# A change to a kernel

A Trainium2 kernel in Tile. Each change is traced through the code before it is run; then its result is given, and at the end why.

## The inputs

From the reference program:

~~~python
D_MODEL = 1024
BATCH = 1
SEQ = 1024
DEPTH = 2
GRID_W = 64
CTX_LEN = 256
N_HEADS_A = 4
DH_A = 64
DV_A = 2 * DH_A
WIDTH_A = N_HEADS_A * DV_A
N_HEADS_B = 4
DK_B = 64
DV_B = 64
WIDTH_BK = N_HEADS_B * DK_B
WIDTH_B = N_HEADS_B * DV_B
FN_GROUPS = 4
FN_GROUP_DIM = 64
WIDTH_C = FN_GROUPS * FN_GROUP_DIM
MIX_WIDTH = WIDTH_A + WIDTH_B + WIDTH_C
PROJ_SIZES = (WIDTH_A, WIDTH_A, WIDTH_A, WIDTH_BK, WIDTH_BK, WIDTH_BK, WIDTH_B, WIDTH_B, WIDTH_C)
PROJ_WIDTH = 3 * WIDTH_A + 3 * WIDTH_BK + 2 * WIDTH_B + WIDTH_C
D_FF = 2816
CONV_W = 3
Q_BLOCK = 128
CHUNK = 64
ROPE_BASE = 10000.0
EPS = 1e-6
kernel_name = 'hybrid_diffattn_hgrn2_fnet_convffn_dit'
_drawn_inputs = setup_inputs
def setup_inputs(seed: int = 0) -> dict:
    key = jax.random.key(seed)
    ks = jax.random.split(key, 20)
    f32 = jnp.float32
    def nrm(k, shape, s):
        return s * jax.random.normal(k, shape, f32)
    return {
        'x': nrm(ks[0], (BATCH, SEQ, D_MODEL), 1.0),
        'c': nrm(ks[1], (BATCH, D_MODEL), 1.0),
        'ctx': nrm(ks[2], (BATCH, CTX_LEN, D_MODEL), 1.0),
        'c_ctx': nrm(ks[3], (D_MODEL,), 1.0),
        'w_ada': nrm(ks[4], (DEPTH, D_MODEL, 6 * D_MODEL), 0.5 * D_MODEL ** -0.5),
        'b_ada': nrm(ks[5], (DEPTH, 6 * D_MODEL), 0.02),
        'norm1_w': 1.0 + nrm(ks[6], (DEPTH, D_MODEL), 0.05),
        'norm2_w': 1.0 + nrm(ks[7], (DEPTH, D_MODEL), 0.05),
        'w_in': nrm(ks[8], (DEPTH, D_MODEL, PROJ_WIDTH), D_MODEL ** -0.5),
        'lam_qk': nrm(ks[9], (DEPTH, 4, DH_A), 0.1),
        'subln_w': 1.0 + nrm(ks[10], (DEPTH, DV_A), 0.05),
        'lb_param': nrm(ks[11], (DEPTH, 2, WIDTH_BK), 0.5),
        'hgrn_norm_w': 1.0 + nrm(ks[12], (DEPTH, DV_B), 0.05),
        'w_fnet': nrm(ks[13], (DEPTH, WIDTH_C, WIDTH_C), WIDTH_C ** -0.5),
        'w_out': nrm(ks[14], (DEPTH, MIX_WIDTH, D_MODEL), MIX_WIDTH ** -0.5),
        'w_up': nrm(ks[15], (DEPTH, D_MODEL, 2 * D_FF), D_MODEL ** -0.5),
        'conv_w': jnp.array([0.0, 1.0, 0.0], f32)[None, :, None] + nrm(ks[16], (DEPTH, CONV_W, 2 * D_FF), 0.2),
        'conv_b': nrm(ks[17], (DEPTH, 2 * D_FF), 0.02),
        'w_down': nrm(ks[18], (DEPTH, D_FF, D_MODEL), D_FF ** -0.5),
        'final_norm_w': 1.0 + nrm(ks[19], (D_MODEL,), 0.05),
    }
def setup_inputs(seed=0):
    import zlib
    import numpy as np
    out = dict(_drawn_inputs(seed))
    spreads = {}
    factors = {'norm1_w': 2.907,
     'lam_qk': 8.0,
     'subln_w': 4.249,
     'hgrn_norm_w': 8.0,
     'conv_b': 6.539,
     'norm2_w': 4.65}
    for name, (base, spread) in spreads.items():
        noise = np.random.default_rng([zlib.crc32(name.encode()), seed]).standard_normal(out[name].shape)
        drawn = base * np.exp(spread * noise) if base else spread * noise
        out[name] = __import__('jax').numpy.asarray(drawn.astype(out[name].dtype))
    for name, factor in factors.items():
        out[name] = (out[name] * factor).astype(out[name].dtype)
    return out
~~~

## The kernel

This version passes the check below. Parts that the changes do not touch are left out, as marked.

~~~python
import math
from contextlib import ExitStack
import concourse.bass as bass
import concourse.tile as tile
from concourse import mybir
from concourse._compat import with_exitstack
F32 = mybir.dt.float32
F32R = mybir.dt.float32r
AF = mybir.ActivationFunctionType
ALU = mybir.AluOpType
AX = mybir.AxisListType
PSUM = bass.MemoryType.PSUM
P = 128
D = 1024
KD = D // P
CTX = 256
LAT = 1024
T = CTX + LAT
DEPTH = 2
NH = 4
DH = 64
CH = 64
NLEV = 7
SG = 256
EB, AHEAD, PC = 2, 1, 1
DFF = 2816
NF = DFF // P
EPS = 1e-6
LAT_CH = [(256, 512), (768, 512)]
CTX_CH = [(0, 256)]
SM = {}
_n = 0
for _l in range(DEPTH):
    for _name, _w in (("b_ada", 48), ("n1", 8), ("n2", 8), ("cw", 132), ("cb", 44), ("sub", 1), ("hg", 1), ("lb", 4)):
        SM[_name, _l] = _n
        _n += _w
SM["fin"] = _n
SM["c"] = _n + 8
NSM = _n + 24
CST = {}
# ... lines 41 to 44 left out
NCST = _n
ROPE_ORDER = [*range(0, 16), *range(32, 48), *range(16, 32), *range(48, 64)]
W_TILES = [*range(8), *range(12, 18), *range(20, 24)]
WT = {n: i for i, n in enumerate(W_TILES)}
def segs(chunks):
    return [(t0 + a, SG) for t0, n in chunks for a in range(0, n, SG)]
def cap(t, off, *dims):
    a = t[:, :] if len(t.shape) == 2 else t
    return bass.AP(a.tensor, a.offset + off, [list(a.ap[0])] + [list(d) for d in dims])
@with_exitstack
def backbone(ctx: ExitStack, tc: tile.TileContext, xt, cvec, wada, wada0, win, winv, wout, wup, wdown, wfn,
             small, lam4, cst, rope, dft, chm, out, dbg=None):
    nc = tc.nc
    V, S, G, PE, DMA = nc.vector, nc.scalar, nc.gpsimd, nc.tensor, nc.sync
    cp = ctx.enter_context(tc.tile_pool(name="const", bufs=1))
    wp = ctx.enter_context(tc.tile_pool(name="w", bufs=3))
    dp = ctx.enter_context(tc.tile_pool(name="dram", bufs=1, space=bass.MemoryType.DRAM))
    cs = cp.tile([P, NCST], F32, name="cs")
    sm = cp.tile([P, NSM], F32, name="sm")
    DMA.dma_start(out=sm, in_=small)
    DMA.dma_start(out=cs, in_=cst)
    def C(name):
        o, w = CST[name]
        return cs[:, o:o + w]
    ident, ones, bdiag = C("id"), C("ones"), C("bd")
    eps_t = cp.tile([P, 1], F32, name="eps_t")
    V.memset(eps_t, EPS)
    one_t = cp.tile([P, 1], F32, name="one_t")
    V.memset(one_t, 1.0)
    vd = [dp.tile([3, T, 256], F32, name=f"vd{l}") for l in range(DEPTH)]
    pj = [dp.tile([NH, 2, P, T], F32, name=f"pj{l}") for l in range(DEPTH)]
    ud = [dp.tile([2, P, T], F32, name=f"ud{l}") for l in range(DEPTH)]
    mgd = [dp.tile([8, P, T], F32, name=f"mgd{l}") for l in range(DEPTH)]
    xsd = dp.tile([KD, P, T], F32, name="xsd")
    csd = dp.tile([2, D], F32, name="csd")
    mod = [[cp.tile([P, 48], F32, name=f"mod{l}_{s}") for s in range(2)] for l in range(DEPTH)]
    scl = [[cp.tile([P, 16], F32, name=f"scl{l}_{s}") for s in range(2)] for l in range(DEPTH)]
    nlam = cp.tile([P, DEPTH], F32, name="nlam")
    subw = cp.tile([P, DEPTH], F32, name="subw")
    lbt = cp.tile([P, 3, 4], F32, name="lbt")
    def mark(label):
        if dbg is not None:
            dbg(label)
    def modcol(l, s, part, k):
        return mod[l][s][:, part * 8 + k: part * 8 + k + 1]
    def load_w(src, n=1024):
        raw = wp.tile([P, 1024], F32, tag="wr", bufs=2, name="wr")
        DMA.dma_start(out=raw[:, :n], in_=src)
        hi = wp.tile([P, 1024], F32R, tag="wh", name="wh")
        S.copy(out=hi[:, :n], in_=raw[:, :n])
        lo = wp.tile([P, 1024], F32R, tag="wl", bufs=2, name="wl")
        G.tensor_tensor(out=lo[:, :n], in0=raw[:, :n], in1=hi[:, :n], op=ALU.subtract)
        return hi, lo
    def terms3(kw):
        first, second = [], []
        for w, c, h in kw:
            first += [(w[0][:, c:c + P], h[0]), (w[0][:, c:c + P], h[1])]
            second.append((w[1][:, c:c + P], h[0]))
        return first + second
    def ada_tiles(pool, l, s, tiles, cb, eng_of, bufs=2):
        for n in tiles:
            raw = pool.tile([P, D], F32, tag="adaw", bufs=bufs, name="adaw")
            DMA.dma_start(out=raw, in_=wada[l, n])
            for si in s:
                acc = mod[l][si][:, n:n + 1]
                junk = pool.tile([P, D], F32, tag="adaj", bufs=1, name="adaj")
                if eng_of() is V:
                    V.scalar_tensor_tensor(out=junk, in0=raw, scalar=1.0, in1=cb[si], op0=ALU.mult, op1=ALU.mult, accum_out=acc)
                else:
                    G.tensor_tensor(out=junk, in0=raw, in1=cb[si], op=ALU.mult)
                    S.activation(out=junk, in_=junk, func=AF.Copy, accum_out=acc)
    def ada_start(pool, psp):
        row = pool.tile([2, D], F32, tag="crow", bufs=1, name="crow")
        DMA.dma_start(out=row, in_=cvec)
        S.activation(out=row, in_=row, func=AF.Silu)
        DMA.dma_start(out=csd, in_=row)
        ct = pool.tile([P, KD, 2], F32, tag="ct", bufs=1, name="ct")
        silu = S.activation(out=ct, in_=sm[:, SM["c"]:SM["c"] + 16].rearrange("p (k s) -> p k s", s=2), func=AF.Silu)
        with tc.issue_after(silu.ins):
            S.preload_act_table_set("natural_log_exp_and_others")
        for i in range(12):
            n0 = (i // 2) * 2 + (i % 2) * 8 if i < 8 else 2 * i
            w = pool.tile([P, KD, 256], F32, tag="adaw", bufs=3, name="adaw")
            DMA.dma_start(out=w, in_=wada0[i])
            ps = psp.tile([P, 2, 2], F32, tag="ada", bufs=2, name="adap")
            for j in range(2):
                for k in range(KD):
                    PE.matmul(ps[:, j, :], lhsT=w[:, k, j * P:(j + 1) * P], rhs=ct[:, k, :], start=(k == 0), stop=(k == KD - 1))
            o = SM["b_ada", 0] + n0
            for s in range(2):
                V.tensor_tensor(out=mod[0][s][:, n0:n0 + 2], in0=ps[:, :, s], in1=sm[:, o:o + 2], op=ALU.add)
                if i < 8 and i % 2:
                    mod_scale(0, s, 0, n0 - 8, n0 - 6)
    def load_c(pool, n):
        cb = []
        for s in range(n):
            t = pool.tile([P, D], F32, tag=f"cb{s}", bufs=1, name="cb")
            DMA.dma_start(out=t, in_=csd[s].partition_broadcast(P))
            cb.append(t)
        return cb
    def mod_bias(l, s, n0, n1):
        o = SM["b_ada", l]
        V.tensor_tensor(out=mod[l][s][:, n0:n1], in0=mod[l][s][:, n0:n1], in1=sm[:, o + n0:o + n1], op=ALU.add)
    def mod_scale(l, s, which, k0=0, k1=KD):
        o = SM["n1" if which == 0 else "n2", l]
        part = 1 if which == 0 else 4
        V.scalar_tensor_tensor(out=scl[l][s][:, which * 8 + k0:which * 8 + k1], in0=mod[l][s][:, part * 8 + k0:part * 8 + k1],
                               scalar=1.0, in1=sm[:, o + k0:o + k1], op0=ALU.add, op1=ALU.mult)
    def ranges(with_ctx):
        return [(256, 1024, 0)] + ([(0, 256, 1)] if with_ctx else [])
    class Rstd:
        def __init__(self, with_ctx, acc, tmp):
            self.lo = 0 if with_ctx else CTX
            self.with_ctx, self.acc, self.tmp, self.n = with_ctx, acc, tmp, 0
        def add(self, x, chunks=None):
            r = slice(self.lo, T)
            if self.n == 0:
                S.activation(out=self.acc[:, r], in_=x[:, r], func=AF.Square)
            else:
                sq = self.tmp()
                S.activation(out=sq[:, r], in_=x[:, r], func=AF.Square)
                V.tensor_tensor(out=self.acc[:, r], in0=self.acc[:, r], in1=sq[:, r], op=ALU.add)
            self.n += 1
        def finish(self, psp, tags=("gl", "gc"), nbuf=(3, 2)):
            acc = self.acc
            pl = psp.tile([P, 1024], F32, tag=tags[0], bufs=nbuf[0], name="ssl")
            for i, (t0, n) in enumerate(LAT_CH):
                PE.matmul(pl[:, i * 512:i * 512 + n], lhsT=ones, rhs=acc[:, t0:t0 + n], start=True, stop=True)
            if self.with_ctx:
                pc = psp.tile([P, 256], F32, tag=tags[1], bufs=nbuf[1], name="ssc")
                PE.matmul(pc, lhsT=ones, rhs=acc[:, 0:256], start=True, stop=True)
            for t0, n, s in ranges(self.with_ctx):
                S.activation(out=acc[:, t0:t0 + n], in_=(pl if s == 0 else pc), func=AF.Ln, scale=1.0 / D, bias=eps_t)
                S.activation(out=acc[:, t0:t0 + n], in_=acc[:, t0:t0 + n], func=AF.Exp, scale=-0.5)
            return acc
    def modulated(xs, rs, l, which, with_ctx, tmp, hp):
        lo = 0 if with_ctx else CTX
        hs = []
        for k in range(KD):
            t = tmp()
            hh = hp.tile([P, T], F32R, tag=f"hh{k}", name="hh")
            hl = hp.tile([P, T], F32R, tag=f"hl{k}", name="hl")
# ... lines 187 to 201 left out
    def mixers(l, hs, hpool, xsrc, ada):
        last = l == DEPTH - 1
# ... lines 204 to 206 left out
        epool = tc.tile_pool(name=f"stage{l}", bufs=2, side="right")
        ep = epool.__enter__()
        with tc.tile_pool(name=f"psg{l}", bufs=3, space=PSUM) as psg:
            def gemm(nt, chunks, evac):
                w = load_w(win[l, nt])
                for t0, n in chunks:
                    ps = psg.tile([P, 512], F32, tag="g", name="g")
                    for i, (a, b) in enumerate(terms3([(w, k * P, hs[k]) for k in range(KD)])):
                        PE.matmul(ps[:, :n], lhsT=a, rhs=b[:, t0:t0 + n], start=(i == 0), stop=(i == 3 * KD - 1))
                    evac(ps[:, :n], t0, n)
            def gemm_v(j):
# ... lines 218 to 224 left out
                for i in range(T // P):
                    ps = psg.tile([P, 512], F32, tag="g", name="gv")
                    for m, (_, a, b) in enumerate(terms):
                        PE.matmul(ps[:, :256], lhsT=a[:, i * P:(i + 1) * P], rhs=b, start=(m == 0), stop=(m == len(terms) - 1))
                    st = ep.tile([P, 512], F32, tag="st", name="st")
                    S.copy(out=st[:, :256], in_=ps[:, :256])
                    DMA.dma_start(out=vd[l][j, i * P:(i + 1) * P, :], in_=st[:, :256])
            def spill(dst):
                def f(ps, t0, n):
                    st = ep.tile([P, 512], F32, tag="st", name="st")
                    S.copy(out=st[:, :n], in_=ps)
                    DMA.dma_start(out=dst[:, t0:t0 + n], in_=st[:, :n])
                return f
            def head(h):
                gemm(4 + h, both, spill(pj[l][h, 0]))
                gemm(h, qch, spill(pj[l][h, 1]))
            with tc.tile_pool(name=f"psx{l}", bufs=5, space=PSUM) as psx:
                with tc.tile_pool(name=f"hgrn{l}", bufs=1, side="right") as gp:
# ... lines 243 to 254 left out
                zpools = [tc.tile_pool(name=f"za{l}", bufs=1, side="right")]
                zps = [zpools[0].__enter__()]
                rpool = tc.tile_pool(name=f"rope{l}", bufs=2, side="right")
                rpp = rpool.__enter__()
                zls = {}
                def ztiles(i):
                    zl = zps[i].tile([P, 2, T], F32R, tag="zl", name="zl")
                    V.memset(zl[64:128, 0, :].bitcast(F32), 0.0)
                    V.memset(zl[0:64, 1, :].bitcast(F32), 0.0)
                    zls[i] = zl
                rows = (slice(0, 64), slice(64, 128))
                def late(h):
                    zk = zps[h % 2].tile([P, 2, T], F32R, tag="zk", name="zk")
                    zq = zps[h % 2].tile([P, 2, T], F32R, tag="zq", name="zq")
                    zl = zls[h % 2]
                    for isq in range(2):
                        for t0, n in (qch if isq else CTX_CH + LAT_CH):
                            cs_ = slice(t0, t0 + n)
                            raw = rpp.tile([P, 512], F32, tag="raw", bufs=1, name="raw")
                            DMA.dma_start(out=raw[:, :n], in_=pj[l][h, isq, :, cs_])
                            if t0 >= CTX:
                                rp = rpp.tile([P, 2, 512], F32, tag="rp", bufs=1, name="rp")
                                DMA.dma_start(out=rp, in_=rope[:, :, t0 - CTX:t0 - CTX + n])
                                rot = rpp.tile([P, 512], F32, tag="rot", bufs=1, name="rot")
# ... lines 279 to 283 left out
                            hi = rpp.tile([P, 512], F32R, tag="hi", bufs=1, name="hi")
                            lw = rpp.tile([P, 512], F32R, tag="lw", bufs=1, name="lw")
                            scale = DH ** -0.5 if isq else 1.0
                            S.activation(out=hi[:, :n], in_=raw[:, :n], func=AF.Copy, scale=scale)
                            V.scalar_tensor_tensor(out=lw[:, :n], in0=raw[:, :n], scalar=scale, in1=hi[:, :n], op0=ALU.mult, op1=ALU.subtract)
                            for c in range(2):
                                r, ro = rows[c], rows[1 - c]
                                to = [(zq, r, hi), (zq, ro, hi), (zl, r, lw)] if isq else [(zk, r, hi), (zk, ro, lw)]
                                for z, rr, part in to:
                                    DMA.dma_start(out=z[rr, c, cs_].bitcast(F32), in_=part[r, :n].bitcast(F32))
                    return zk, zq, zl
                mark("fnet")
                with tc.tile_pool(name=f"fnet{l}", bufs=1, side="right") as fp:
                    fnet(l, fp, psx, not last)
                    mark("fill2")
                    ztiles(0)
                    zs = [late(0)]
                    head(3)
                    gemm_v(1)
                hpool.__exit__(None, None, None)
        zpools.append(tc.tile_pool(name=f"zb{l}", bufs=1, side="right"))
        zps.append(zpools[1].__enter__())
        ztiles(1)
        MA = (4, 5, 6)
        with tc.tile_pool(name=f"mga{l}", bufs=len(MA), side="left") as mga:
            with tc.tile_pool(name=f"att{l}", bufs=2, side="left") as ap, tc.tile_pool(name=f"psa{l}", bufs=2, space=PSUM) as pst:
                mark("att")
                attention(l, ap, zs, lambda h: zs.append(late(h)), pst)
                mark("mga")
                ms = load_merge(l, MA, mga, last)
            zpools[1].__exit__(None, None, None)
            rpool.__exit__(None, None, None)
            zpools[0].__exit__(None, None, None)
            epool.__exit__(None, None, None)
            xpool = tc.tile_pool(name=f"x{l + 1}", bufs=1, side="right")
            xp = xpool.__enter__()
            xs = [xp.tile([P, T], F32, tag=f"x{k}", name="xs") for k in range(KD)]
            mark("wout")
            MB = (7, 0, 1, 2, 3)
            npool = tc.tile_pool(name=f"ns{l}", bufs=1, side="right")
            np_ = npool.__enter__()
            norm = Rstd(not last, np_.tile([P, T], F32, tag="acc", name="acc"), lambda: np_.tile([P, T], F32, tag="sq", bufs=2, name="sq"))
            with tc.tile_pool(name=f"mgb{l}", bufs=len(MB), side="left") as mgb, tc.tile_pool(name=f"psw{l}", bufs=8, space=PSUM) as psg:
                with tc.tile_pool(name=f"ada{l}", bufs=1, side="left") as pre:
                    if last:
                        ada(pre, 0)
                    ms += load_merge(l, MB, mgb, last)
                    wout_all(l, xs, ms, psg, xsrc, last, norm)
                    mark("ada")
                    ada(pre, 1)
        return xs, xpool, norm, npool
    def load_merge(l, ks, mgp, last):
        ms = []
        for k in ks:
            mh = mgp.tile([P, T], F32R, tag="mh", name="mh")
            ml = mgp.tile([P, T], F32R, tag="ml", name="ml")
            for t0, n in LAT_CH + ([] if last else CTX_CH):
                raw = mgp.tile([P, 512], F32, tag="mraw", bufs=2, name="mraw")
                DMA.dma_start(out=raw[:, :n], in_=mgd[l][k, :, t0:t0 + n])
                S.copy(out=mh[:, t0:t0 + n], in_=raw[:, :n])
                G.tensor_tensor(out=ml[:, t0:t0 + n], in0=raw[:, :n], in1=mh[:, t0:t0 + n], op=ALU.subtract)
            ms.append((k, (mh, ml)))
        return ms
    def wout_all(l, xs, ms, psg, xsrc, last, norm):
        lo = 256 if last else 0
        for d in range(KD):
            DMA.dma_start(out=xs[d][:, lo:], in_=xsrc[d][:, lo:])
            w = load_w(wout[l, d])
            for t0, n in LAT_CH + ([] if last else CTX_CH):
                ps = psg.tile([P, 512], F32, tag="g", name="g")
                for i, (a, b) in enumerate(terms3([(w, k * P, m) for k, m in ms])):
                    PE.matmul(ps[:, :n], lhsT=a, rhs=b[:, t0:t0 + n], start=(i == 0), stop=(i == 3 * KD - 1))
                V.scalar_tensor_tensor(out=xs[d][:, t0:t0 + n], in0=ps[:, :n], scalar=modcol(l, 0 if t0 else 1, 2, d), in1=xs[d][:, t0:t0 + n],
                                       op0=ALU.mult, op1=ALU.add)
            norm.add(xs[d])
    def logsig(gp, ps, n, want_m):
        w = gp.tile([P, 512], F32, tag="w", bufs=2, name="w")
        S.activation(out=w[:, :n], in_=ps, func=AF.Abs)
        S.activation(out=w[:, :n], in_=w[:, :n], func=AF.Exp, scale=-1.0)
        S.activation(out=w[:, :n], in_=w[:, :n], func=AF.Ln, bias=one_t)
        g = gp.tile([P, 512], F32, tag="g", bufs=2, name="g")
        V.scalar_tensor_tensor(out=g[:, :n], in0=ps, scalar=0.0, in1=w[:, :n], op0=ALU.min, op1=ALU.subtract)
        if want_m:
            V.scalar_tensor_tensor(out=w[:, :n], in0=ps, scalar=0.0, in1=w[:, :n], op0=ALU.max, op1=ALU.add)
        return g, w
    def hgrn_pair(l, p, gp, psx, gemm, gemm_v, both, qch):
        last = l == DEPTH - 1
        NCK = T // CH
        kk = gp.tile([P, 2, T], F32, tag="kk", name="kk")
        uw = gp.tile([P, 2, T], F32, tag="uw", name="uw")
        tb = gp.tile([P, 2, NCK], F32, tag="tb", name="tb")
        q = gp.tile([P, T], F32, tag="q", name="q")
        vt = gp.tile([P, T // P, P], F32, tag="vt", name="vt")
        ds = gp.tile([P, 2, NCK, CH], F32, tag="ds", name="ds")
# ... lines 378 to 398 left out
        def qev(ps, t0, n):
            S.copy(out=q[:, t0:t0 + n], in_=ps)
        def gev(ps, t0, n):
            g, _ = logsig(gp, ps, n, False)
            S.activation(out=g[:, :n], in_=g[:, :n], func=AF.Exp)
            V.tensor_tensor(out=g[:, :n], in0=ps, in1=g[:, :n], op=ALU.mult)
            DMA.dma_start(out=mgd[l][4 + p, :, t0:t0 + n], in_=g[:, :n])
# ... lines 406 to 413 left out
        for t0, n in segs(both):
            g0, ng = t0 // P, n // P
            kt = gp.tile([P, 2, SG], F32, tag="A", bufs=2, name="kt")
# ... lines 417 to 423 left out
            for g in range(0, ng, 2):
                tp = psx.tile([P, 2, 2, P], F32, tag="x", name="tp")
# ... lines 426 to 428 left out
                ts = gp.tile([P, 2, 2, P], F32, tag="kts", bufs=2, name="kts")
                S.copy(out=ts, in_=tp)
                kts.append(ts)
            dps = [psx.tile([P, 4, 2, CH], F32, tag="x", name="dps") for _ in range(2)]
# ... lines 433 to 442 left out
        dec = gp.tile([P, 2, NCK], F32, tag="dec", name="dec")
        S.activation(out=dec, in_=tb, func=AF.Exp)
# ... lines 445 to 450 left out
        before = [{orders[d][i]: orders[d][i - 1] for i in range(1, NCK)} for d in range(2)]
        qp = gp.tile([P, 2, 2, SG], F32, tag="qp", name="qp")
        V.memset(qp[0:64, :, 1, :], 0.0)
        V.memset(qp[64:128, :, 0, :], 0.0)
        for t0, n in segs(qch):
            g0, ng, c0, nk = t0 // P, n // P, t0 // CH, n // CH
            e2 = gp.tile([P, 2, SG], F32, tag="A", bufs=2, name="e2")
# ... lines 458 to 468 left out
            for lev in range(NLEV):
                A = gp.tile([P, SG], F32, tag=f"LA{lev}", bufs=1, name="LA")
                if lev < NLEV - 1:
                    m = 1 << lev
                    nb = n // (2 * m)
                    B = gp.tile([P, SG], F32, tag=f"LB{lev}", bufs=1, name="LB")
                    E = gp.tile([P, 2, SG], F32, tag="E", bufs=2, name="E")
# ... lines 476 to 491 left out
            for g in range(ng):
                for h in range(2):
                    sp = psx.tile([P, NLEV, CH], F32, tag="x", name="sp")
# ... lines 495 to 499 left out
                    mk = gp.tile([P, NLEV, CH], F32, tag="mk", bufs=2, name="mk")
                    V.tensor_tensor(out=mk, in0=sp, in1=C("mask").rearrange("p (l t) -> p l t", t=CH), op=ALU.mult)
                    sc = gp.tile([P, CH], F32, tag="sc", bufs=4, name="sc")
                    V.tensor_reduce(out=sc, in_=mk.rearrange("p l t -> p t l"), axis=AX.X, op=ALU.add)
                    scs[g, h] = sc
            o = gp.tile([P, SG], F32, tag="o", bufs=1, name="o")
            for g in range(ng):
                for j in range(2):
                    c = c0 + 2 * g + j
                    ops = psx.tile([P, CH], F32, tag="x", name="ops")
# ... lines 510 to 519 left out
            sq = gp.tile([P, SG], F32, tag="sq", bufs=1, name="sq")
            S.activation(out=sq[:, :n], in_=o[:, :n], func=AF.Square)
            ss = psx.tile([P, 512], F32, tag="x", name="ss")
# ... lines 523 to 526 left out
            gt = gp.tile([P, SG], F32, tag="gt", bufs=1, name="gt")
            DMA.dma_start(out=gt[:, :n], in_=mgd[l][4 + p, :, t0:t0 + n])
            V.scalar_tensor_tensor(out=o[:, :n], in0=o[:, :n], scalar=sm[:, hw:hw + 1], in1=gt[:, :n], op0=ALU.mult, op1=ALU.mult)
            rec = gp.tile([P, SG], F32, tag="rec", bufs=1, name="rec")
            V.tensor_tensor(out=rec[:, :n], in0=o[:, :n], in1=sq[:, :n], op=ALU.mult)
            DMA.dma_start(out=mgd[l][4 + p, :, t0:t0 + n], in_=rec[:, :n])
    def fnet(l, fp, psx, with_ctx):
        wf = fp.tile([P, 2, 256], F32, name="wf")
        DMA.dma_start(out=wf, in_=wfn[l])
        cm = fp.tile([P, 2, 2, P], F32, name="cm")
        DMA.dma_start(out=cm, in_=chm)
        alt = fp.tile([P, 512], F32, name="alt")
        DMA.dma_start(out=alt, in_=dft[2, 0, :, 0, :])
        for t0, L, s in ranges(with_ctx):
            H = L // 2
            nl = H // P
            dm = fp.tile([P, 2, 4, 512], F32, tag="dm", name="dm")
# ... lines 544 to 547 left out
            for i in range(2):
                u = fp.tile([P, 1024], F32, tag="u", name="u")
                DMA.dma_start(out=u[:, :L], in_=ud[l][i, :, t0:t0 + L])
                ue = fp.tile([P, 512], F32, tag="ue", bufs=2, name="ue")
                uo = fp.tile([P, 512], F32, tag="uo", name="uo")
# ... lines 553 to 557 left out
                ve = fp.tile([P, 4, 2, P], F32, tag="ve", name="ve")
                for lt in range(0, nl, 2):
                    n2 = min(2, nl - lt)
                    vp = psx.tile([P, 2, 2, P], F32, tag="x", name="vp")
# ... lines 562 to 566 left out
                u2 = fp.tile([P, 2], F32, tag="u2", bufs=2, name="u2")
                V.tensor_copy(out=u2[:, 0:1], in_=u[:, H:H + 1])
                junk = fp.tile([P, 512], F32, tag="ue", bufs=2, name="junk")
# ... lines 570 to 572 left out
                sp = psx.tile([P, 2], F32, tag="x", name="sp2")
                PE.matmul(sp, lhsT=cm[:, s, 0, :], rhs=u2, start=True, stop=True)
                s2 = fp.tile([P, 2], F32, tag="s2", bufs=2, name="s2")
                V.tensor_copy(out=s2, in_=sp)
                pq = [psx.tile([P, 512], F32, tag="x", name="pq") for _ in range(2)]
# ... lines 578 to 580 left out
                pt = fp.tile([P, 512], F32, tag="ue", bufs=2, name="pt")
                V.scalar_tensor_tensor(out=pt[:, :H], in0=alt[:, :H], scalar=s2[:, 0:1], in1=pq[0][:, :H], op0=ALU.mult, op1=ALU.add)
                y = fp.tile([P, 1024], F32, tag="y", bufs=2, name="y")
# ... lines 584 to 587 left out
            for nt in range(2):
                for c0 in range(0, L, 512):
                    n = min(512, L)
                    fps = psx.tile([P, 512], F32, tag="x", name="fps")
                    for i in range(2):
                        PE.matmul(fps[:, :n], lhsT=wf[:, i, nt * P:(nt + 1) * P], rhs=ys[i][:, c0:c0 + n], start=(i == 0), stop=(i == 1))
                    fo = fp.tile([P, 512], F32, tag="ue", bufs=2, name="fo")
                    S.copy(out=fo[:, :n], in_=fps[:, :n])
                    DMA.dma_start(out=mgd[l][6 + nt, :, t0 + c0:t0 + c0 + n], in_=fo[:, :n])
    def attention(l, ap, zs, more, pst):
        last = l == DEPTH - 1
        q0 = 256 if last else 0
        def prep(h):
            if len(zs) == h:
                more(h)
            zk, zq, zl = zs[h]
            vt = ap.tile([P, T // P, P], F32, tag="vt", name="vt")
            DMA.dma_start(out=vt, in_=vd[l][h // 2, :, h % 2 * P:(h % 2 + 1) * P].rearrange("(g p) v -> p g v", p=P))
            oh = ap.tile([P, 10, P], F32, tag="oh", name="oh")
            st = ap.tile([P, 4, 10], F32, tag="st", name="st")
            heads[h] = {"zk": zk, "zq": zq, "zl": zl, "vt": vt, "oh": oh, "st": st}
        def post(h):
# ... lines 610 to 616 left out
            for b0 in range(a, b, 4):
                nb = min(4, b - b0)
                tp = pst.tile([P, 512], F32, tag="t", name="tp")
                for j in range(nb):
                    PE.transpose(tp[:, j * P:(j + 1) * P], oh[:, b0 + j, :], ident)
                mo = ap.tile([P, 512], F32, tag="mo", name="mo")
                S.activation(out=mo[:, :nb * P], in_=tp[:, :nb * P], func=AF.Copy, scale=subw[:, l:l + 1])
                DMA.dma_start(out=mgd[l][h, :, b0 * P:(b0 + nb) * P], in_=mo[:, :nb * P])
        def scores(h, qt):
# ... lines 626 to 630 left out
            mx = ap.tile([P, 6], F32, tag="mx", bufs=4, name="mx")
            for c in range(2):
                sp = pst.tile([P, 1536], F32, tag="s", name="sp")
# ... lines 634 to 639 left out
                e = ap.tile([P, T], F32, tag=f"e{c}", bufs=EB, name="e")
# ... lines 641 to 643 left out
        def values(h, qt, nk, mx, es_):
# ... lines 645 to 653 left out
            at = ap.tile([P, 10, P], F32, tag="at", name="at")
            for b in range(0, nk // P, 4):
                nb = min(4, nk // P - b)
                tp = pst.tile([P, 512], F32, tag="t", name="tp")
# ... lines 658 to 660 left out
            op = pst.tile([P, P], F32, tag="t", name="op")
            for j in range(nk // P):
                PE.matmul(op, lhsT=at[:, j, :], rhs=vt[:, j, :], start=(j == 0), stop=(j == nk // P - 1))
            V.tensor_copy(out=oh[:, qt, :], in_=op)
            jk = ap.tile([P, P], F32, tag="jk", name="jk")
            S.activation(out=jk, in_=op, func=AF.Square, accum_out=st[:, 2, qt:qt + 1])
        heads = {}
        qts = list(range(q0 // P, 10))
# ... lines 669 to 671 left out
        def finish():
            h, qt, a = pend.pop(0)
            values(h, qt, *a)
            if qt == qts[-1]:
                post(h)
        for h, qt in work:
            if qt == qts[0]:
                mark(f"att{h}")
            pend.append((h, qt, scores(h, qt)))
            if h + 1 < NH and qt == qts[2]:
                prep(h + 1)
            if len(pend) > AHEAD:
                finish()
        while pend:
            finish()
    def gemm_t(psp, terms, with_ctx, evac):
        pl = psp.tile([P, 1024], F32, tag="gl", bufs=3, name="gl")
        nt = len(terms)
        for i, (t0, n) in enumerate(LAT_CH):
            for j, (a, b) in enumerate(terms):
                PE.matmul(pl[:, i * 512:i * 512 + n], lhsT=a, rhs=b[:, t0:t0 + n], start=(j == 0), stop=(j == nt - 1))
        pc = None
        if with_ctx:
            pc = psp.tile([P, 256], F32, tag="gc", bufs=2, name="gc")
            for j, (a, b) in enumerate(terms):
                PE.matmul(pc, lhsT=a, rhs=b[:, 0:256], start=(j == 0), stop=(j == nt - 1))
        evac(pl, 256, 1024, 0)
        if with_ctx:
            evac(pc, 0, 256, 1)
    def phase_c(l, xs, hs, psp, fp, norm, PART=2):
        last = l == DEPTH - 1
        lo = 256 if last else 0
        if True:
            cw, cb = SM["cw", l], SM["cb", l]
            def conv(nt):
                w = load_w(wup[l, nt])
                terms = terms3([(w, k * P, hs[k]) for k in range(KD)])
                cv = fp.tile([P, T], F32, tag="cv", bufs=3, name="cv")
                def tap(j):
                    return sm[:, cw + nt * 3 + j:cw + nt * 3 + j + 1]
                def ev(ps, t0, n, s):
                    S.activation(out=cv[:, t0:t0 + n], in_=ps, func=AF.Identity, scale=tap(1), bias=sm[:, cb + nt:cb + nt + 1])
                    V.scalar_tensor_tensor(out=cv[:, t0 + 1:t0 + n], in0=ps[:, 0:n - 1], scalar=tap(0), in1=cv[:, t0 + 1:t0 + n], op0=ALU.mult, op1=ALU.add)
                    V.scalar_tensor_tensor(out=cv[:, t0:t0 + n - 1], in0=ps[:, 1:n], scalar=tap(2), in1=cv[:, t0:t0 + n - 1], op0=ALU.mult, op1=ALU.add)
                gemm_t(psp, terms, not last, ev)
                return cv
            def up(f):
                g = conv(f)
                silu = S.activation(out=g[:, lo:], in_=g[:, lo:], func=AF.Silu)
                if f == NF - 1:
                    with tc.issue_after(silu.ins):
                        S.preload_act_table_set("natural_log_exp_and_others")
                v = conv(NF + f)
                V.tensor_tensor(out=v[:, lo:], in0=g[:, lo:], in1=v[:, lo:], op=ALU.mult)
                ah = fp.tile([P, T], F32R, tag="ah", bufs=PART + 1, name="ah")
                al = fp.tile([P, T], F32R, tag="al", bufs=PART + 1, name="al")
                S.copy(out=ah[:, lo:], in_=v[:, lo:])
                V.tensor_tensor(out=al[:, lo:], in0=v[:, lo:], in1=ah[:, lo:], op=ALU.subtract)
                return ah, al
            def down(fs, end=False):
                ws = [(load_w(wdown[l, f]), a) for f, a in fs]
                for d in range(KD):
                    terms = terms3([(w, d * P, act) for w, act in ws])
                    def ev(ps, t0, n, s, d=d):
                        V.scalar_tensor_tensor(out=xs[d][:, t0:t0 + n], in0=ps, scalar=modcol(l, s, 5, d), in1=xs[d][:, t0:t0 + n],
                                               op0=ALU.mult, op1=ALU.add)
                    gemm_t(psp, terms, not last, ev)
                    if end:
                        norm.add(xs[d])
            todo = []
            for f in range(NF):
                todo.append((f, up(f)))
                if len(todo) == PART + 1:
                    down(todo[:PART])
                    todo = todo[PART:]
            down(todo, True)
    turn = [0]
    def eng():
        turn[0] += 1
        return G if turn[0] % 3 == 1 else V
    xpool = tc.tile_pool(name="x0", bufs=1, side="right")
    xp = xpool.__enter__()
    xs = [xp.tile([P, T], F32, tag=f"x{k}", name="xs") for k in range(KD)]
    prepool = tc.tile_pool(name="pre0", bufs=1, side="right")
    pre = prepool.__enter__()
    pspool = tc.tile_pool(name="ps0", bufs=1, space=PSUM)
    ps0 = pspool.__enter__()
    n1 = tc.tile_pool(name="n1", bufs=1, side="right")
    np_ = n1.__enter__()
    hpool = tc.tile_pool(name="h0", bufs=1, side="left")
    hp = hpool.__enter__()
    mark("norm1_0")
    def ntmp():
        return np_.tile([P, T], F32, tag="t", bufs=2, name="t")
    norm = Rstd(True, np_.tile([P, T], F32, tag="acc", name="acc"), ntmp)
    for k in range(KD):
        DMA.dma_start(out=xs[k], in_=xt[k])
        norm.add(xs[k])
    rs = norm.finish(ps0, nbuf=(1, 1))
    mark("ada_first")
    ada_start(pre, ps0)
    mark("mod1_0")
    hs = modulated(xs, rs, 0, 0, True, ntmp, hp)
    if True:
        lq = pre.tile([P, DEPTH, 4, DH], F32, tag="lq", name="lq")
        DMA.dma_start(out=lq, in_=lam4)
        lt = pre.tile([P, DEPTH, 2, DH], F32, tag="lt", name="lt")
        V.tensor_tensor(out=lt, in0=lq[:, :, 0:4:2, :], in1=lq[:, :, 1:4:2, :], op=ALU.mult)
        ls = pre.tile([P, DEPTH, 2], F32, tag="ls", name="ls")
        V.tensor_reduce(out=ls, in_=lt, axis=AX.X, op=ALU.add)
        S.activation(out=ls, in_=ls, func=AF.Exp)
        for l in range(DEPTH):
            li = 0.8 - 0.6 * math.exp(-0.3 * l)
            V.tensor_tensor(out=nlam[:, l:l + 1], in0=ls[:, l, 1:2], in1=ls[:, l, 0:1], op=ALU.subtract)
            V.tensor_scalar(out=nlam[:, l:l + 1], in0=nlam[:, l:l + 1], scalar1=-li, scalar2=None, op0=ALU.add)
            V.tensor_scalar(out=subw[:, l:l + 1], in0=sm[:, SM["sub", l]:SM["sub", l] + 1], scalar1=1.0 - li, scalar2=None, op0=ALU.mult)
        x0, x1 = (sm[:, SM["lb", i]:SM["lb", i] + 4] for i in range(2))
        lw = pre.tile([P, 3, 4], F32, tag="lw", name="lw")
        V.tensor_tensor(out=lw[:, 0, :], in0=x0, in1=x1, op=ALU.max)
        V.tensor_tensor(out=lw[:, 1, :], in0=x0, in1=lw[:, 0, :], op=ALU.subtract)
        V.tensor_tensor(out=lw[:, 2, :], in0=x1, in1=lw[:, 0, :], op=ALU.subtract)
        lx = pre.tile([P, 3, 4], F32, tag="lx", name="lx")
        S.activation(out=lx[:, 1:3, :], in_=lw[:, 1:3, :], func=AF.Exp)
        V.tensor_tensor(out=lx[:, 0, :], in0=lx[:, 1, :], in1=lx[:, 2, :], op=ALU.add)
        S.activation(out=lx[:, 0, :], in_=lx[:, 0, :], func=AF.Ln)
        V.tensor_tensor(out=lbt[:, 0, :], in0=lw[:, 2, :], in1=lx[:, 0, :], op=ALU.subtract)
        V.tensor_tensor(out=lbt[:, 1, :], in0=lw[:, 1, :], in1=lx[:, 0, :], op=ALU.subtract)
        V.tensor_tensor(out=lbt[:, 2, :], in0=x0, in1=x1, op=ALU.subtract)
    for p_ in (n1, pspool, prepool, xpool):
        p_.__exit__(None, None, None)
    def ada0(pre, part):
        cb = load_c(pre, 2)
        for ll, tiles in ((0, range(24, 48)), (1, range(0, 16))):
            ada_tiles(pre, ll, (0, 1), tiles, cb, eng)
            for s in range(2):
                mod_bias(ll, s, tiles[0], tiles[-1] + 1)
                mod_scale(ll, s, 1 - ll)
    def ada1(pre, part):
        cb = load_c(pre, 1)
        n0, n1 = ((16, 24), (24, 48))[part]
        ada_tiles(pre, 1, (0,), range(n0, n1), cb, eng)
        mod_bias(1, 0, n0, n1)
        if part:
            mod_scale(1, 0, 1)
    for l in range(DEPTH):
        last = l == DEPTH - 1
        src = [xt[k] for k in range(KD)] if l == 0 else [xsd[k] for k in range(KD)]
        xs, xpool, norm, npool = mixers(l, hs, hpool, src, ada0 if l == 0 else ada1)
        pspool = tc.tile_pool(name=f"psbc{l}", bufs=1, space=PSUM)
        psp = pspool.__enter__()
        h2pool = tc.tile_pool(name=f"h2{l}", bufs=1, side="left")
        hp = h2pool.__enter__()
        mark(f"norm2_{l}")
        with tc.tile_pool(name=f"n2{l}", bufs=2, side="right") as n2:
            rs = norm.finish(psp)
            hs = modulated(xs, rs, l, 1, not last, lambda: n2.tile([P, T], F32, tag="t", name="t"), hp)
        npool.__exit__(None, None, None)
        mark(f"ffn_{l}")
        fpool = tc.tile_pool(name=f"ffn{l}", bufs=2, side="right")
        fp = fpool.__enter__()
        def ftmp():
            return fp.tile([P, T], F32, tag="cv", bufs=3, name="t")
        norm = Rstd(not last, fp.tile([P, T], F32R, tag="ah", bufs=3, name="acc").bitcast(F32), ftmp)
        phase_c(l, xs, hs, psp, fp, norm)
        rs = norm.finish(psp)
        h2pool.__exit__(None, None, None)
        if not last:
            mark("norm1_1")
            for k in range(KD):
                DMA.dma_start(out=xsd[k][:, CTX:], in_=xs[k][:, CTX:])
            hpool = tc.tile_pool(name=f"h{l + 1}", bufs=1, side="left")
            hs = modulated(xs, rs, l + 1, 0, True, ftmp, hpool.__enter__())
        else:
            mark("final")
            for k in range(KD):
                o = ftmp()
                V.scalar_tensor_tensor(out=o[:, CTX:], in0=xs[k][:, CTX:], scalar=sm[:, SM["fin"] + k:SM["fin"] + k + 1], in1=rs[:, CTX:],
                                       op0=ALU.mult, op1=ALU.mult)
                DMA.dma_start(out=out[k], in_=o[:, CTX:])
        for p_ in (fpool, pspool, xpool):
            p_.__exit__(None, None, None)
def _constants(np):
    f32 = np.float32
    cst = np.zeros((P, NCST), f32)
    def put(name, a):
        o, w = CST[name]
        cst[:, o:o + w] = a
# ... lines 859 to 865 left out
    for lev in range(NLEV - 1):
        m = 1 << lev
        mk[:, lev] = (s[:, None] // (2 * m) == t[None] // (2 * m)) & (s[:, None] // m != t[None] // m)
    mk[:, NLEV - 1] = s[:, None] == t[None]
    put("mask", mk.reshape(P, -1))
    put("rst", (np.arange(512) % CH != 0)[None])
    half = DH // 2
    inv = (10000.0 ** (-np.arange(0, half, 2, dtype=np.float64) / half)).astype(f32)
    pos_r = np.repeat(np.arange(LAT // 64), 64).astype(f32)
    pos_c = np.tile(np.arange(64), LAT // 64).astype(f32)
# ... lines 876 to 882 left out
    for si, L in enumerate((LAT, CTX)):
        H = L // 2
        ij = (np.arange(H)[:, None] * np.arange(H)[None]) % L
        for a, f in enumerate((np.cos, np.sin)):
            m = f(2 * np.pi * ij / L)
            dft[a, si, :, :H // P, :H] = m.reshape(H // P, P, H).transpose(1, 0, 2)
    dft[2, 0, :, 0:2, :] = np.where(np.arange(1024) % 2 == 0, 1.0, -1.0).reshape(1, 2, 512)
    ij = (np.arange(64)[:, None] * np.arange(64)[None]) % 64
    chm = np.zeros((P, 2, 2, P), f32)
    for si, L in enumerate((LAT, CTX)):
        for a, f in enumerate((np.cos, np.sin)):
            chm[:, si, a] = np.kron(np.eye(2), f(2 * np.pi * ij / 64)) / math.sqrt(64 * L)
    return cst, rope, dft, chm
def _layout(np, i):
    A = np.ascontiguousarray
    i = {k: np.asarray(v) for k, v in i.items()}
    def wt(w):
        l, k, n = w.shape
        return A(w.reshape(l, k // P, P, n // P, P).transpose(0, 3, 2, 1, 4)).reshape(l, n // P, P, k)
    def cols(v):
        return v.reshape(-1, P).T
    xt = np.concatenate([i["ctx"][0], i["x"][0]], axis=0).T.reshape(KD, P, T)
    small = np.zeros((P, NSM), np.float32)
    for l in range(DEPTH):
        def put(name, a):
            small[:, SM[name, l]:SM[name, l] + a.shape[1]] = a
        put("b_ada", cols(i["b_ada"][l]))
        put("n1", cols(i["norm1_w"][l]))
        put("n2", cols(i["norm2_w"][l]))
        put("cw", i["conv_w"][l].reshape(3, 44, P).transpose(2, 1, 0).reshape(P, 132))
        put("cb", cols(i["conv_b"][l]))
        put("sub", i["subln_w"][l].reshape(P, 1))
        put("hg", np.concatenate([i["hgrn_norm_w"][l]] * 2).reshape(P, 1))
        put("lb", i["lb_param"][l].reshape(4, P).T)
    small[:, SM["fin"]:SM["fin"] + 8] = cols(i["final_norm_w"])
    small[:, SM["c"]:SM["c"] + 16] = np.stack([cols(i["c"][0]), cols(i["c_ctx"])], axis=-1).reshape(P, 16)
    cst, rope, dft, chm = _constants(np)
    qk = np.arange(i["w_in"].shape[2])
    qk[:1024] = (np.arange(16)[:, None] * DH + np.array(ROPE_ORDER)[None]).reshape(-1)
    return {
        "xt": A(xt),
        "cvec": A(np.stack([i["c"][0], i["c_ctx"]])),
        "wada": A(i["w_ada"].transpose(0, 2, 1)).reshape(DEPTH, 48, P, D),
        "wada0": A(i["w_ada"][0, :, :3072].reshape(KD, P, 12, 256)[:, :, [0, 4, 1, 5, 2, 6, 3, 7, 8, 9, 10, 11]].transpose(2, 1, 0, 3)),
        "win": A(wt(i["w_in"][:, :, qk])[:, W_TILES]),
        "winv": A(np.stack([i["w_in"][:, :, c:c + 256].reshape(DEPTH, 2, 4, P, 256).transpose(0, 1, 3, 2, 4).reshape(DEPTH, 2, P, 1024)
                            for c in (1024, 1280, 2304)], axis=1)),
        "wout": wt(i["w_out"]),
        "wup": wt(i["w_up"]),
        "wdown": A(i["w_down"].reshape(DEPTH, NF, P, D)),
        "wfn": A(i["w_fnet"].reshape(DEPTH, 2, P, 256).transpose(0, 2, 1, 3)),
        "small": small,
        "lam4": A(np.broadcast_to(i["lam_qk"][None], (P, DEPTH, 4, DH))),
        "cst": cst, "rope": rope, "dft": dft, "chm": chm,
    }
def kernel(**inputs):
    import numpy as _np
    import concourse.bacc as _bacc
    import concourse.tile as _tile
    from concourse import mybir as _mybir
    from concourse.bass_utils import run_bass_kernel_spmd as _run
    nc = _bacc.Bacc("TRN2", target_bir_lowering=False, num_devices=1)
    arrays = _layout(_np, inputs)
    args = {k: nc.dram_tensor(k, a.shape, _mybir.dt.from_np(a.dtype), kind="ExternalInput").ap() for k, a in arrays.items()}
    args["out"] = nc.dram_tensor("out", (KD, P, LAT), _mybir.dt.float32, kind="ExternalOutput").ap()
# ... lines 948 to 950 left out
    o = r.results[0]["out"]
    return _np.ascontiguousarray(o.reshape(D, LAT).T).reshape(1, LAT, D)
~~~

## The check

Each version is built for the chip and then run in the instruction-level simulator with its race detector on. The run must end, and the outputs must be finite and agree with the reference within bounds. A version can fail by a data race, a semaphore race, a deadlock, NaN or inf, wrong values, a read of memory that it has not written, or a refusal by the build. The simulator fills memory that was never written with NaN and refuses most reads of bytes that still belong to an earlier tile. Tile gives a tile its slot at its first write; tiles of one tag take their slots in the order in which the code first writes them, while other ready work may be reordered; a deadlock over slots is found when the kernel is built.

## Change 1, to the kernel above

~~~diff
--- before.py
+++ after.py
@@ -5,6 +5,7 @@
 from concourse import mybir
 from concourse._compat import with_exitstack
 F32 = mybir.dt.float32
+BF16 = mybir.dt.bfloat16
 F32R = mybir.dt.float32r
 AF = mybir.ActivationFunctionType
 ALU = mybir.AluOpType
@@ -122,19 +123,46 @@
         silu = S.activation(out=ct, in_=sm[:, SM["c"]:SM["c"] + 16].rearrange("p (k s) -> p k s", s=2), func=AF.Silu)
         with tc.issue_after(silu.ins):
             S.preload_act_table_set("natural_log_exp_and_others")
-        for i in range(12):
-            n0 = (i // 2) * 2 + (i % 2) * 8 if i < 8 else 2 * i
+        for i in range(8):
+            n0 = (i // 2) * 2 + (i % 2) * 8
             w = pool.tile([P, KD, 256], F32, tag="adaw", bufs=3, name="adaw")
             DMA.dma_start(out=w, in_=wada0[i])
-            ps = psp.tile([P, 2, 2], F32, tag="ada", bufs=2, name="adap")
+            ps = psp.tile([2, 256], F32, tag="ada", bufs=2, name="adap")
+            for k in range(KD):
+                PE.matmul(ps, lhsT=ct[:, k, :], rhs=w[:, k, :], start=(k == 0), stop=(k == KD - 1))
+            r = pool.tile([2, 256], F32, tag="adar", bufs=2, name="adar")
+            S.copy(out=r, in_=ps)
+            tp = psp.tile([P, 2, 2], F32, tag="adat", bufs=2, name="adat")
             for j in range(2):
-                for k in range(KD):
-                    PE.matmul(ps[:, j, :], lhsT=w[:, k, j * P:(j + 1) * P], rhs=ct[:, k, :], start=(k == 0), stop=(k == KD - 1))
+                PE.transpose(tp[:, j, :], r[:, j * P:(j + 1) * P], ident[0:2, 0:2])
             o = SM["b_ada", 0] + n0
             for s in range(2):
-                V.tensor_tensor(out=mod[0][s][:, n0:n0 + 2], in0=ps[:, :, s], in1=sm[:, o:o + 2], op=ALU.add)
-                if i < 8 and i % 2:
+                V.tensor_tensor(out=mod[0][s][:, n0:n0 + 2], in0=tp[:, :, s], in1=sm[:, o:o + 2], op=ALU.add)
+                if i % 2:
                     mod_scale(0, s, 0, n0 - 8, n0 - 6)
+    def ada_quarters(pool, l, s, tiles):
+        part = pool.tile([P, len(s), 4, len(tiles)], F32, tag=f"part{len(s)}{len(tiles)}", bufs=1, name="part")
+        for q in range(4):
+            cb = []
+            for si in s:
+                t = pool.tile([P, 256], F32, tag=f"cq{si}", bufs=1, name="cq")
+                DMA.dma_start(out=t, in_=csd[si, q * 256:(q + 1) * 256].partition_broadcast(P))
+                cb.append(t)
+            for i, n in enumerate(tiles):
+                raw = pool.tile([P, 256], F32, tag="adaq", bufs=2, name="adaq")
+                DMA.dma_start(out=raw, in_=wada[l, n, :, q * 256:(q + 1) * 256])
+                for si in s:
+                    junk = pool.tile([P, 256], BF16, tag="adaj", bufs=1, name="adaj")
+                    V.scalar_tensor_tensor(out=junk, in0=raw, scalar=1.0, in1=cb[si], op0=ALU.mult, op1=ALU.mult,
+                                           accum_out=part[:, si, q, i:i + 1])
+                yield
+        n0, n1 = tiles[0], tiles[-1] + 1
+        for si in s:
+            m = mod[l][si][:, n0:n1]
+            V.tensor_tensor(out=m, in0=part[:, si, 0], in1=part[:, si, 1], op=ALU.add)
+            for q in (2, 3):
+                V.tensor_tensor(out=m, in0=m, in1=part[:, si, q], op=ALU.add)
+            mod_bias(l, si, n0, n1)
     def load_c(pool, n):
         cb = []
         for s in range(n):
@@ -325,12 +353,11 @@
             norm = Rstd(not last, np_.tile([P, T], F32, tag="acc", name="acc"), lambda: np_.tile([P, T], F32, tag="sq", bufs=2, name="sq"))
             with tc.tile_pool(name=f"mgb{l}", bufs=len(MB), side="left") as mgb, tc.tile_pool(name=f"psw{l}", bufs=8, space=PSUM) as psg:
                 with tc.tile_pool(name=f"ada{l}", bufs=1, side="left") as pre:
-                    if last:
-                        ada(pre, 0)
+                    mark("ada")
+                    ada(pre)
+                    mark("wout")
                     ms += load_merge(l, MB, mgb, last)
                     wout_all(l, xs, ms, psg, xsrc, last, norm)
-                    mark("ada")
-                    ada(pre, 1)
         return xs, xpool, norm, npool
     def load_merge(l, ks, mgp, last):
         ms = []
@@ -698,7 +725,7 @@
         evac(pl, 256, 1024, 0)
         if with_ctx:
             evac(pc, 0, 256, 1)
-    def phase_c(l, xs, hs, psp, fp, norm, PART=2):
+    def phase_c(l, xs, hs, psp, fp, norm, rest, PART=2):
         last = l == DEPTH - 1
         lo = 256 if last else 0
         if True:
@@ -741,6 +768,8 @@
             todo = []
             for f in range(NF):
                 todo.append((f, up(f)))
+                for _ in range(32 if f < 1 else 8):
+                    next(rest, None)
                 if len(todo) == PART + 1:
                     down(todo[:PART])
                     todo = todo[PART:]
@@ -799,24 +828,25 @@
         V.tensor_tensor(out=lbt[:, 2, :], in0=x0, in1=x1, op=ALU.subtract)
     for p_ in (n1, pspool, prepool, xpool):
         p_.__exit__(None, None, None)
-    def ada0(pre, part):
+    def ada0(pre):
         cb = load_c(pre, 2)
-        for ll, tiles in ((0, range(24, 48)), (1, range(0, 16))):
-            ada_tiles(pre, ll, (0, 1), tiles, cb, eng)
+        for n0, n1 in ((16, 24), (24, 40)):
+            ada_tiles(pre, 0, (0, 1), range(n0, n1), cb, eng)
             for s in range(2):
-                mod_bias(ll, s, tiles[0], tiles[-1] + 1)
-                mod_scale(ll, s, 1 - ll)
-    def ada1(pre, part):
-        cb = load_c(pre, 1)
-        n0, n1 = ((16, 24), (24, 48))[part]
-        ada_tiles(pre, 1, (0,), range(n0, n1), cb, eng)
-        mod_bias(1, 0, n0, n1)
-        if part:
-            mod_scale(1, 0, 1)
+                mod_bias(0, s, n0, n1)
+        for s in range(2):
+            mod_scale(0, s, 1)
+    def ada_rest(pool):
+        yield from ada_quarters(pool, 0, (0, 1), range(40, 48))
+        yield from ada_quarters(pool, 1, (0, 1), range(0, 16))
+        for s in range(2):
+            mod_scale(1, s, 0)
+        yield from ada_quarters(pool, 1, (0,), range(16, 48))
+        mod_scale(1, 0, 1)
     for l in range(DEPTH):
         last = l == DEPTH - 1
         src = [xt[k] for k in range(KD)] if l == 0 else [xsd[k] for k in range(KD)]
-        xs, xpool, norm, npool = mixers(l, hs, hpool, src, ada0 if l == 0 else ada1)
+        xs, xpool, norm, npool = mixers(l, hs, hpool, src, ada0 if l == 0 else lambda pre: None)
         pspool = tc.tile_pool(name=f"psbc{l}", bufs=1, space=PSUM)
         psp = pspool.__enter__()
         h2pool = tc.tile_pool(name=f"h2{l}", bufs=1, side="left")
@@ -832,7 +862,10 @@
         def ftmp():
             return fp.tile([P, T], F32, tag="cv", bufs=3, name="t")
         norm = Rstd(not last, fp.tile([P, T], F32R, tag="ah", bufs=3, name="acc").bitcast(F32), ftmp)
-        phase_c(l, xs, hs, psp, fp, norm)
+        rpool = tc.tile_pool(name=f"rest{l}", bufs=1, side="right")
+        phase_c(l, xs, hs, psp, fp, norm, iter(()) if last else ada_rest(rpool.__enter__()))
+        if not last:
+            rpool.__exit__(None, None, None)
         rs = norm.finish(psp)
         h2pool.__exit__(None, None, None)
         if not last:
@@ -923,7 +956,7 @@
         "xt": A(xt),
         "cvec": A(np.stack([i["c"][0], i["c_ctx"]])),
         "wada": A(i["w_ada"].transpose(0, 2, 1)).reshape(DEPTH, 48, P, D),
-        "wada0": A(i["w_ada"][0, :, :3072].reshape(KD, P, 12, 256)[:, :, [0, 4, 1, 5, 2, 6, 3, 7, 8, 9, 10, 11]].transpose(2, 1, 0, 3)),
+        "wada0": A(i["w_ada"][0, :, :2048].reshape(KD, P, 8, 256)[:, :, [0, 4, 1, 5, 2, 6, 3, 7]].transpose(2, 1, 0, 3)),
         "win": A(wt(i["w_in"][:, :, qk])[:, W_TILES]),
         "winv": A(np.stack([i["w_in"][:, :, c:c + 256].reshape(DEPTH, 2, 4, P, 256).transpose(0, 1, 3, 2, 4).reshape(DEPTH, 2, P, 1024)
                             for c in (1024, 1280, 2304)], axis=1)),
~~~

### Trace

1. Hunks in order.
 - `BF16` is defined.
 - `ada_start`: 8 trips instead of 12; PSUM `ps` [2,256] (tag `ada`), SBUF `r` [2,256] (`adar`, 2 slots), PSUM `tp` [P,2,2] (`adat`, 2 slots), two transposes.
 - New generator `ada_quarters`: tags `part…`, `cq0`/`cq1`, `adaq`, `adaj` (bf16).
 - `mixers`: one `ada(pre)` before the merge load and `wout_all`.
 - `phase_c`: takes `rest` and advances it 32 times at f=0, 8 times after.
 - `ada0` covers layer 0 columns 16..39; `ada_rest` covers the others; `ada1` goes.
 - Layer loop: pool `rest{l}` around `phase_c`.
 - `_layout`: `wada0` has 8 blocks.

2. `ada_start`, operands. `PE.matmul(ps, lhsT=ct[:, k, :], rhs=w[:, k, :], ...)` has stationary [128,2] and moving [128,256], so the output is [2,256] fp32, 1 KiB in one bank. The group of k=0..7 starts with `start=(k == 0)`. `S.copy(out=r, in_=ps)` is a legal ScalarE PSUM read. `PE.transpose(tp[:, j, :], r[:, j*P:(j+1)*P], ident[0:2, 0:2])` turns [2,128] into [128,2], all fp32. The two transposes write disjoint columns of one bank and nothing accumulates there; the Trainium skill's PSUM page says `first_mm` clears bits, not data. The second therefore leaves the first's values.

3. Do the indices agree? Trip 0: block 0, n0=0. Trip 1: block 4 (columns 1024..1279), n0=8. Trip 4: list entry 2, n0=4. Trip 7: block 7, n0=6+8=14. `tp[:, :, s]` runs over j, so column n0+j receives `r[s, j*128+p]`, the right feature. `mod_scale(0, s, 0, n0-8, n0-6)` on odd trips reads columns just written. `wada0` keeps 2048 columns in 8 blocks, and its list has 8 entries.

4. PSUM of `ps0`: `gl` 2 banks in one slot, `gc` 1, `ada` 2, `adat` 2: 7 of 8. It fits.

5. Who writes each `mod` column of layer 0 before use? 0..15: `ada_start`, before `modulated(xs, rs, 0, 0, ...)`. 16..23: `ada0`, traced before `wout_all` reads part 2. 24..39: `ada0`, and `mod_scale(0, s, 1)` reads 32..39 afterwards. 40..47 (part 5) now come from the generator, for both streams. `wada` still holds all 48 tiles, and `csd` was written by `DMA.dma_start(out=csd, in_=row)`.

6. Is part 5 complete before `down` reads it? The first quarter pass has 4*8=32 yields. At f=0 the 32 `next` calls stop on the 32nd yield, before the sums. That leaves `mod[0]` columns 40..47 unwritten after f=0. At f=0 `todo` has length 1 and `down` is not called. At f=1 the 33rd `next` resumes, runs the sums and `mod_bias`, then starts layer 1; `todo` is 2. Only at f=2 is `todo` 3 and `down(todo[:PART])` traced. The gate is written first, so the question closes.

7. Does the generator finish? Yields: 32 + 4*16 + 4*32 = 224; finishing needs a 225th call. Calls: 32 + 21*8 = 232. At f=21 it has ended, and `next(rest, None)` absorbs the extra 7. Hence `mod_scale(1, 0, 1)` runs inside `phase_c`, before the pool exits and before `modulated(..., l + 1, ...)`. `mod_scale(1, s, 0)` follows both streams' columns 0..15. Layer 1 reads stream 1 only in norm1; with `last` every later range is latent only, so skipping stream 1 for 16..47 is sound. On layer 1 `iter(())` yields nothing.

8. `ada_quarters` arithmetic. `part[:, si, q, i:i+1]` is [P,1] inside [P,len(s),4,len(tiles)]; every si, q, i is written once. The final sums add q=0,1, then 2, then 3, giving 1024 products, and the bias is added once. `wada[l, n, :, q*256:(q+1)*256]` and `csd[si, same range]` match features. The three calls use tags `part28`, `part216`, `part132`, so no shape is shared.

9. Does the bf16 `junk` spoil the sum? Nothing reads `junk`; the value used is `accum_out` in an fp32 `part`. The VectorE page of the Trainium skill gives fp32 internal compute, and the accumulator is read separately to its own output. The accumulation destination is not low precision. The Trainium skill does not say that a narrow main output restricts the accumulator. Both inputs are fp32 SBUF tiles starting at partition 0, which also avoids the different-quadrant hazard.

10. Could slots or queues cycle? `adaq` has 2 slots: the load for item 2 waits for item 0's VectorE reads, already traced. `cq0` for q=1 waits for the last q=0 read, traced before it. `junk` is VectorE only. Waits always point to earlier work, and weight loads behind these on the SP queue never feed it. The `mod`, `part` and `csd` accesses are tracked tiles, so semaphores are generated for them.

11. Space during the layer 0 FFN, bytes per partition: w 7*4096=28672; `h2` 16*5120=81920; x 40960; ffn 9*5120=46080. Sum 197632. Small constants other than `cs`: 3160, about 3300 with padding. `rest`: 256+512+512+2048+2048+512=5888. Without `cs`: about 206820. The `CST` widths are partly left out; the visible uses (`id`, `ones`, `bd` at 128 each, `mask` 448, `rst` 512) give 5376. Total about 212200 against about 212800. It is tight, but fits on the visible names; an unseen constant over about 160 columns would break it.

12. Space in the opening: x 40960, w 28672, constants about 8670, `crow` 4096, `ct` 64, `adaw` 24576, `adar` 2048, n1 15360, h0 81920, `lq`/`lt` and the small tiles about 3230. Total about 209600, below the limit.

13. Pool nesting: `rest0` is entered on the right after `ffn0` and exits before it. `h2` is on the left. The name `rpool` inside `mixers` is a separate local. The ada pool of layer 1 is simply empty.

14. Weighing: no certain fault was found. The riskiest new access is the late write of `mod[0][s][:, 40:48]`, closed by `if len(todo) == PART + 1:`, which holds `down` until f=2, after the 33rd `next`. What remains is the thin SBUF margin and builder acceptance of the bf16 main output. The forecast is that it passes.

Verdict before the run: it passes the check (chance of passing: 78 in 100).

### Result

The version read memory that it had not written, or went out of bounds.

~~~text
RuntimeError: Attempt to read data for sbuf tensor mod1_0_83 (id: 12) accessed memory that's uninitialized
~~~

## Trying a fix

The message names `mod1_0`, the tile `mod[1][0]`; its 83 and id 12 give no column. `NF` is 2816/128 = 22, so `phase_c` calls `next` 32 + 21*8 = 200 times, not the 232 of step 7. `ada_rest` yields 32 + 64 + 128 = 224 times and needs call 225 to run its last sums. Call 200 stops in the third `ada_quarters`, at 104 of 128 items, so `mod[1][0]` columns 16..47 and `mod_scale(1, 0, 1)` are never traced. Layer 1's `wout_all` then reads `modcol(l, 0, 2, d)`, columns 16..23. The change set this off by its count in `range(32 if f < 1 else 8)`. A repair must supply 25 more calls inside `phase_c`, while pool `rest0` is open. Raising the later count keeps the work spread out: 9 gives 221, 10 gives 242.

~~~diff
--- before.py
+++ after.py
@@ -769,5 +769,5 @@
             for f in range(NF):
                 todo.append((f, up(f)))
-                for _ in range(32 if f < 1 else 8):
+                for _ in range(32 if f < 1 else 10):
                     next(rest, None)
                 if len(todo) == PART + 1:
~~~

Call 225 falls at f=20, since 32 + 20*10 = 232, so layer 1's sums, bias and `mod_scale(1, 0, 1)` are traced before `rest0` exits. Part 5 of layer 0 is still complete at f=1, before the first `down`. No tile or tag is added, so space is unchanged. The remaining risk is a value error that the stopped run hid, chiefly in the sums taken beside the bf16 `junk`. A pass is likely. Chance of passing: 90 in 100.

The patched version passed the check.

The run confirms that finishing `ada_rest` removes the unwritten read and that no further fault shows; the patched version was not run on a chip. The patch cures the fault and gives up nothing of the change. "A repair must supply 25 more calls inside `phase_c`" is too narrow: a loop that drains the generator after `phase_c`, before `rpool.__exit__`, would also do, and would not depend on a count.

## Why change 1 failed

The rule, from the code: a generator's tail runs only if it is advanced past its last yield, and `next(rest, None)` reports no shortfall. Columns 0..15 of layer 1 were written from the 97th call, so its norm1 was served. Before the change, `ada1` filled the later columns by ordinary calls. On a chip (not run), the gate would take leftover SBUF bytes, giving wrong results; the code settles this harm.

The trace in hindsight. Step 7 went wrong. It asked the right question and got 224 yields and the 225th call right, then wrote "Calls: 32 + 21*8 = 232". The claims that at f=21 the generator "has ended", that `next(rest, None)` absorbs "the extra 7", and that `mod_scale(1, 0, 1)` runs inside `phase_c` all fall with it. The printed constants were enough to show the shortfall.

Step 14 then named the layer 0 write of columns 40..47 as the riskiest access. That gate does hold, as step 6 found, but the layer 1 columns were the ones left unwritten. Step 5 traced writers for layer 0 only; the same table for `mod[1][0]`, with its reads in `wout_all`, would have led back to this count. The patched version keeps the gate of step 6 and changes only the later count.

To carry over. When straight-line writes move into a generator advanced a fixed number of times, compare total `next` calls with yields plus one, recomputing the product, because `next(rest, None)` hides a generator that is left unfinished as well as one that has ended.
